# Filler matmuls on TensorE in the MLA attention head walk, to keep its clock up while it waits for PSUM tiles

A Trainium2 kernel in raw Bass, reviewed for correctness before it was run.

## The reference

~~~python
import math
import jax
import jax.numpy as jnp
from jax import lax
import numpy as np
D_MODEL = 1024
BATCH = 1
SEQ = 512
DEPTH = 4
CHUNK = 64
N_META = 16
N_MIXERS = 4
EPS = 1e-6
NEG_INF = -1e30
ROPE_BASE = 10000.0
Q_BLOCK = 128
MLA_HEADS = 8
MLA_NOPE = 128
MLA_ROPE = 64
MLA_V = 128
MLA_QK = MLA_NOPE + MLA_ROPE
MLA_Q_LORA = 384
MLA_KV_LORA = 256
HGRN_EXPAND = 128
HGRN_HEADS = D_MODEL // HGRN_EXPAND
HGRN_DK = HGRN_EXPAND
HGRN_DV = D_MODEL // HGRN_HEADS
HGRN_CHUNK = 16
S5_GROUP = 16
S5_GROUPS = D_MODEL // S5_GROUP
S5_STATE = 64
S5_DT_MIN = 1e-3
S5_DT_MAX = 1e-1
RET_HEADS = 4
RET_DK = D_MODEL // RET_HEADS
RET_DV = 2 * RET_DK
FFN_HIDDEN = 2816
CONV_WIDTH = 3
N_MLA_L = (DEPTH + 3) // 4
N_HGRN_L = (DEPTH + 2) // 4
N_S5_L = (DEPTH + 1) // 4
N_RET_L = DEPTH // 4
kernel_name = "chunk_causal_hybrid_trunk"
F32 = jnp.float32
def rms_norm(x, g):
    xf = x.astype(F32)
    y = xf * lax.rsqrt(jnp.mean(xf * xf, axis=-1, keepdims=True) + EPS)
    return (y * g.astype(F32)).astype(x.dtype)
def rope_tables(n_pos, dim):
    inv_freq = 1.0 / (ROPE_BASE ** (jnp.arange(0, dim, 2, dtype=F32) / dim))
    ang = jnp.arange(n_pos, dtype=F32)[:, None] * inv_freq[None, :]
    return jnp.cos(ang), jnp.sin(ang)
def apply_rope(x, cos, sin):
    half = x.shape[-1] // 2
    x1, x2 = x[..., :half], x[..., half:]
    c = cos[None, :, None, :].astype(x.dtype)
    s = sin[None, :, None, :].astype(x.dtype)
    return jnp.concatenate([x1 * c - x2 * s, x1 * s + x2 * c], axis=-1)
def pad_front(t, n):
    return jnp.pad(t, [(0, 0), (n, 0)] + [(0, 0)] * (t.ndim - 2))
def chunk_ids(n_pos):
    real = 1 + jnp.arange(n_pos - N_META, dtype=jnp.int32) // CHUNK
    return jnp.concatenate([jnp.zeros((N_META,), jnp.int32), real])
def mla_mixer(a, w_down, g_cq, g_ckv, w_uq, w_ukv, g_qhead, g_khead, w_o, cos, sin, cid):
    B, L, _ = a.shape
    H = MLA_HEADS
    down = a @ w_down
    c_q = rms_norm(down[..., :MLA_Q_LORA], g_cq)
    c_kv = rms_norm(down[..., MLA_Q_LORA:MLA_Q_LORA + MLA_KV_LORA], g_ckv)
    k_pe = down[..., MLA_Q_LORA + MLA_KV_LORA:]
    q = (c_q @ w_uq).reshape(B, L, H, MLA_QK)
    kv = (c_kv @ w_ukv).reshape(B, L, H, MLA_NOPE + MLA_V)
    k = jnp.concatenate(
        [kv[..., :MLA_NOPE], jnp.broadcast_to(k_pe[:, :, None, :], (B, L, H, MLA_ROPE))], axis=-1)
    v = kv[..., MLA_NOPE:]
    q = rms_norm(q, g_qhead)
    k = rms_norm(k, g_khead)
    q = jnp.concatenate([q[..., :MLA_NOPE], apply_rope(q[..., MLA_NOPE:], cos, sin)], axis=-1)
    k = jnp.concatenate([k[..., :MLA_NOPE], apply_rope(k[..., MLA_NOPE:], cos, sin)], axis=-1)
    scale = MLA_QK ** -0.5
    def attend(qb, kb, vb, mask):
        s = jnp.einsum("bqhd,bkhd->bhqk", qb, kb).astype(F32) * scale
        s = jnp.where(mask[None, None], s, NEG_INF)
        p = jax.nn.softmax(s, axis=-1).astype(vb.dtype)
        return jnp.einsum("bhqk,bkhd->bqhd", p, vb)
    o_meta = attend(q[:, :N_META], k[:, :N_META], v[:, :N_META], jnp.ones((N_META, N_META), bool))
    n_real = L - N_META
    n_blk = n_real // Q_BLOCK
    q_blk = q[:, N_META:].reshape(B, n_blk, Q_BLOCK, H, MLA_QK).transpose(1, 0, 2, 3, 4)
    cid_blk = cid[N_META:].reshape(n_blk, Q_BLOCK)
    o_real = lax.map(lambda args: attend(args[0], k, v, cid[None, :] <= args[1][:, None]),
                     (q_blk, cid_blk))
    o_real = o_real.transpose(1, 0, 2, 3, 4).reshape(B, n_real, H, MLA_V)
    o = jnp.concatenate([o_meta, o_real], axis=1).reshape(B, L, H * MLA_V)
    return o @ w_o
def gla_chunkwise(q, k, v, log_f, chunk):
    B, L, H, DK = q.shape
    DV = v.shape[-1]
    n_pad = (-L) % chunk
    NC = (L + n_pad) // chunk
    def to_chunks(t):
        return pad_front(t, n_pad).reshape(B, NC, chunk, H, t.shape[-1]).transpose(1, 0, 3, 2, 4)
    qc, kc, vc, gc = map(to_chunks, (q, k, v, log_f))
    G = jnp.cumsum(gc, axis=3)
    G_last = G[..., -1:, :]
    q_dec = qc * jnp.exp(G)
    k_inv = kc * jnp.exp(-G)
    k_tail = kc * jnp.exp(G_last - G)
    causal = jnp.tril(jnp.ones((chunk, chunk), bool))
    attn = jnp.where(causal, jnp.einsum("nbhid,nbhjd->nbhij", q_dec, k_inv), 0.0)
    o_intra = jnp.einsum("nbhij,nbhjv->nbhiv", attn, vc)
    def step(state, xs):
        qd, kt, vv, gl = xs
        o_inter = jnp.einsum("bhid,bhdv->bhiv", qd, state)
        state = state * jnp.exp(gl)[:, :, 0, :, None] + jnp.einsum("bhjd,bhjv->bhdv", kt, vv)
        return state, o_inter
    _, o_inter = lax.scan(step, jnp.zeros((B, H, DK, DV), F32), (q_dec, k_tail, vc, G_last))
    o = (o_intra + o_inter).transpose(1, 0, 3, 2, 4).reshape(B, NC * chunk, H, DV)
    return o[:, n_pad:]
def hgrn2_mixer(a, w_in, lb, g_o, w_o):
    B, L, _ = a.shape
    H = HGRN_HEADS
    q, f, i_in, g = jnp.split(a @ w_in, 4, axis=-1)
    q = jax.nn.silu(q.astype(F32))
    forget = lb + (1.0 - lb) * jax.nn.sigmoid(f.astype(F32))
    log_f = jnp.log(forget)
    k = 1.0 - forget
    shp = (B, L, H, HGRN_DK)
    o = gla_chunkwise(q.reshape(shp), k.reshape(shp),
                      i_in.astype(F32).reshape(B, L, H, HGRN_DV), log_f.reshape(shp), HGRN_CHUNK)
    o = rms_norm(o, g_o).reshape(B, L, H * HGRN_DV) * jax.nn.silu(g.astype(F32))
    return o.astype(a.dtype) @ w_o
def _complex_affine_combine(e1, e2):
    a1r, a1i, b1r, b1i = e1
    a2r, a2i, b2r, b2i = e2
    return (a2r * a1r - a2i * a1i,
            a2r * a1i + a2i * a1r,
            a2r * b1r - a2i * b1i + b2r,
            a2r * b1i + a2i * b1r + b2i)
def s5_mixer(a, lam_re, lam_im, log_dt, b_re, b_im, c_re, c_im, d_skip, w_glu):
    B, L, D = a.shape
    G, P, K, C = S5_GROUPS, S5_STATE, S5_GROUP, CHUNK
    lam_re, lam_im = lam_re.astype(F32), lam_im.astype(F32)
    b_re, b_im = b_re.astype(F32), b_im.astype(F32)
    c_re, c_im = c_re.astype(F32), c_im.astype(F32)
    dt = jnp.exp(log_dt.astype(F32))[:, None]
    mag = jnp.exp(lam_re * dt)
    abar_re = mag * jnp.cos(lam_im * dt)
    abar_im = mag * jnp.sin(lam_im * dt)
    den = lam_re * lam_re + lam_im * lam_im
    zoh_re = ((abar_re - 1.0) * lam_re + abar_im * lam_im) / den
    zoh_im = (abar_im * lam_re - (abar_re - 1.0) * lam_im) / den
    bbar_re = zoh_re[..., None] * b_re - zoh_im[..., None] * b_im
    bbar_im = zoh_re[..., None] * b_im + zoh_im[..., None] * b_re
    steps = (jnp.arange(C, dtype=F32) + 1.0)[:, None, None] * dt[None]
    pmag = jnp.exp(lam_re[None] * steps)
    pow_re = pmag * jnp.cos(lam_im[None] * steps)
    pow_im = pmag * jnp.sin(lam_im[None] * steps)
    n_pad = (-L) % C
    NC = (L + n_pad) // C
    u = pad_front(a.astype(F32), n_pad).reshape(B, NC, C, G, K).transpose(1, 0, 2, 3, 4)
    def step(carry, uc):
        xr0, xi0 = carry
        bu_re = jnp.einsum("bcgk,gpk->bcgp", uc, bbar_re)
        bu_im = jnp.einsum("bcgk,gpk->bcgp", uc, bbar_im)
        ar = jnp.broadcast_to(abar_re, bu_re.shape)
        ai = jnp.broadcast_to(abar_im, bu_im.shape)
        _, _, xr, xi = lax.associative_scan(_complex_affine_combine, (ar, ai, bu_re, bu_im), axis=1)
        xr = xr + pow_re * xr0[:, None] - pow_im * xi0[:, None]
        xi = xi + pow_re * xi0[:, None] + pow_im * xr0[:, None]
        y = jnp.einsum("bcgp,gkp->bcgk", xr, c_re) - jnp.einsum("bcgp,gkp->bcgk", xi, c_im)
        return (xr[:, -1], xi[:, -1]), y
    zeros = jnp.zeros((B, G, P), F32)
    _, y = lax.scan(step, (zeros, zeros), u)
    y = y.transpose(1, 0, 2, 3, 4).reshape(B, NC * C, D)[:, n_pad:]
    y = jax.nn.gelu(y + d_skip.astype(F32) * a.astype(F32))
    val, gate = jnp.split(y.astype(a.dtype) @ w_glu, 2, axis=-1)
    return val * jax.nn.sigmoid(gate)
def retention_mixer(a, w_in, gn_g, w_o, cos, sin):
    B, L, _ = a.shape
    H, DK, DV, C = RET_HEADS, RET_DK, RET_DV, CHUNK
    qk_w = H * DK
    q, k, v, g = jnp.split(a @ w_in, [qk_w, 2 * qk_w, 2 * qk_w + H * DV], axis=-1)
    q = apply_rope(q.reshape(B, L, H, DK), cos, sin).astype(F32)
    k = apply_rope(k.reshape(B, L, H, DK), cos, sin).astype(F32) * (DK ** -0.5)
    v = v.reshape(B, L, H, DV).astype(F32)
    n_pad = (-L) % C
    NC = (L + n_pad) // C
    def to_chunks(t):
        return pad_front(t, n_pad).reshape(B, NC, C, H, t.shape[-1]).transpose(1, 0, 3, 2, 4)
    qc, kc, vc = map(to_chunks, (q, k, v))
    log_gamma = jnp.log(1.0 - jnp.exp2(-5.0 - jnp.arange(H, dtype=F32)))
    pos = jnp.arange(C, dtype=F32)
    diff = pos[:, None] - pos[None, :]
    decay = jnp.where(diff >= 0, jnp.exp(diff[None] * log_gamma[:, None, None]), 0.0)
    scores = jnp.einsum("nbhid,nbhjd->nbhij", qc, kc) * decay
    o_intra = jnp.einsum("nbhij,nbhjv->nbhiv", scores, vc)
    q_decay = jnp.exp((pos[None, :] + 1.0) * log_gamma[:, None])[..., None]
    k_decay = jnp.exp((C - 1.0 - pos[None, :]) * log_gamma[:, None])[..., None]
    chunk_decay = jnp.exp(C * log_gamma)[:, None, None]
    def step(state, xs):
        qi, ki, vi = xs
        o_inter = jnp.einsum("bhid,bhdv->bhiv", qi * q_decay, state)
        state = state * chunk_decay + jnp.einsum("bhjd,bhjv->bhdv", ki * k_decay, vi)
        return state, o_inter
    _, o_inter = lax.scan(step, jnp.zeros((B, H, DK, DV), F32), (qc, kc, vc))
    o = (o_intra + o_inter).transpose(1, 0, 3, 2, 4).reshape(B, NC * C, H, DV)[:, n_pad:]
    mu = jnp.mean(o, axis=-1, keepdims=True)
    var = jnp.mean(jnp.square(o - mu), axis=-1, keepdims=True)
    o = ((o - mu) * lax.rsqrt(var + EPS)).reshape(B, L, H * DV)
    o = o * gn_g.astype(F32) * jax.nn.silu(g.astype(F32))
    return o.astype(a.dtype) @ w_o
def conv_glu_ffn(a, w_up, conv_w, conv_b, w_down):
    u = a @ w_up
    u = lax.conv_general_dilated(
        u, conv_w[:, None, :].astype(u.dtype), window_strides=(1,),
        padding=[(CONV_WIDTH - 1, 0)], dimension_numbers=("NWC", "WIO", "NWC"),
        feature_group_count=u.shape[-1]) + conv_b.astype(u.dtype)
    gate, val = jnp.split(u, 2, axis=-1)
    return (jax.nn.silu(gate) * val) @ w_down
def setup_inputs(seed: int = 0) -> dict:
    key = jax.random.key(seed)
    ks = iter(jax.random.split(key, 40))
    D = D_MODEL
    def nrm(shape, scale):
        return jax.random.normal(next(ks), shape, F32) * scale
    def gain(shape):
        return 1.0 + 0.02 * jax.random.normal(next(ks), shape, F32)
    n_a, n_b, n_c, n_d = N_MLA_L, N_HGRN_L, N_S5_L, N_RET_L
    return {
        "x": nrm((BATCH, SEQ, D), 1.0),
        "meta_tokens": nrm((N_META, D), 1.0),
        "norm_mix_g": gain((DEPTH, D)),
        "norm_ffn_g": gain((DEPTH, D)),
        "mla_w_down": nrm((n_a, D, MLA_Q_LORA + MLA_KV_LORA + MLA_ROPE), D ** -0.5),
        "mla_cq_norm_g": gain((n_a, MLA_Q_LORA)),
        "mla_ckv_norm_g": gain((n_a, MLA_KV_LORA)),
        "mla_w_uq": nrm((n_a, MLA_Q_LORA, MLA_HEADS * MLA_QK), MLA_Q_LORA ** -0.5),
        "mla_w_ukv": nrm((n_a, MLA_KV_LORA, MLA_HEADS * (MLA_NOPE + MLA_V)), MLA_KV_LORA ** -0.5),
        "mla_q_head_g": gain((n_a, MLA_QK)),
        "mla_k_head_g": gain((n_a, MLA_QK)),
        "mla_w_o": nrm((n_a, MLA_HEADS * MLA_V, D), (MLA_HEADS * MLA_V) ** -0.5),
        "hgrn_w_in": nrm((n_b, D, 4 * D), D ** -0.5),
        "hgrn_lb_logits": nrm((DEPTH, HGRN_HEADS * HGRN_DK), 0.1),
        "hgrn_o_norm_g": gain((n_b, HGRN_DV)),
        "hgrn_w_o": nrm((n_b, D, D), D ** -0.5),
        "s5_lam_re": -0.5 + nrm((n_c, S5_GROUPS, S5_STATE), 0.01),
        "s5_lam_im": jnp.pi * jnp.arange(S5_STATE, dtype=F32)[None, None, :] + nrm((n_c, S5_GROUPS, S5_STATE), 0.01),
        "s5_log_dt": jax.random.uniform(next(ks), (n_c, S5_GROUPS), F32,
                                        minval=math.log(S5_DT_MIN), maxval=math.log(S5_DT_MAX)),
        "s5_b_re": nrm((n_c, S5_GROUPS, S5_STATE, S5_GROUP), (2 * S5_GROUP) ** -0.5),
        "s5_b_im": nrm((n_c, S5_GROUPS, S5_STATE, S5_GROUP), (2 * S5_GROUP) ** -0.5),
        "s5_c_re": nrm((n_c, S5_GROUPS, S5_GROUP, S5_STATE), (2 * S5_STATE) ** -0.5),
        "s5_c_im": nrm((n_c, S5_GROUPS, S5_GROUP, S5_STATE), (2 * S5_STATE) ** -0.5),
        "s5_d": nrm((n_c, D), 1.0),
        "s5_w_glu": nrm((n_c, D, 2 * D), D ** -0.5),
        "ret_w_in": nrm((n_d, D, 2 * RET_HEADS * RET_DK + 2 * RET_HEADS * RET_DV), D ** -0.5),
        "ret_gn_g": gain((n_d, RET_HEADS * RET_DV)),
        "ret_w_o": nrm((n_d, RET_HEADS * RET_DV, D), (RET_HEADS * RET_DV) ** -0.5),
        "ffn_w_up": nrm((DEPTH, D, 2 * FFN_HIDDEN), D ** -0.5),
        "ffn_conv_w": nrm((DEPTH, CONV_WIDTH, 2 * FFN_HIDDEN), CONV_WIDTH ** -0.5),
        "ffn_conv_b": nrm((DEPTH, 2 * FFN_HIDDEN), 0.01),
        "ffn_w_down": nrm((DEPTH, FFN_HIDDEN, D), FFN_HIDDEN ** -0.5),
    }
def reference(x, meta_tokens, norm_mix_g, norm_ffn_g,
              mla_w_down, mla_cq_norm_g, mla_ckv_norm_g, mla_w_uq, mla_w_ukv, mla_q_head_g, mla_k_head_g, mla_w_o,
              hgrn_w_in, hgrn_lb_logits, hgrn_o_norm_g, hgrn_w_o,
              s5_lam_re, s5_lam_im, s5_log_dt, s5_b_re, s5_b_im, s5_c_re, s5_c_im, s5_d, s5_w_glu,
              ret_w_in, ret_gn_g, ret_w_o,
              ffn_w_up, ffn_conv_w, ffn_conv_b, ffn_w_down):
    B = x.shape[0]
    L = x.shape[1] + N_META
    h = jnp.concatenate(
        [jnp.broadcast_to(meta_tokens[None].astype(x.dtype), (B, N_META, D_MODEL)), x], axis=1)
    cid = chunk_ids(L)
    cos_a, sin_a = rope_tables(L, MLA_ROPE)
    cos_d, sin_d = rope_tables(L, RET_DK)
    lb_cum = jnp.cumsum(jax.nn.softmax(hgrn_lb_logits.astype(F32), axis=0), axis=0)
    lb_all = lb_cum - lb_cum[0:1]
    for i in range(DEPTH):
        m, j = i % N_MIXERS, i // N_MIXERS
        a = rms_norm(h, norm_mix_g[i])
        if m == 0:
            y = mla_mixer(a, mla_w_down[j], mla_cq_norm_g[j], mla_ckv_norm_g[j], mla_w_uq[j], mla_w_ukv[j],
                          mla_q_head_g[j], mla_k_head_g[j], mla_w_o[j], cos_a, sin_a, cid)
        elif m == 1:
            y = hgrn2_mixer(a, hgrn_w_in[j], lb_all[i], hgrn_o_norm_g[j], hgrn_w_o[j])
        elif m == 2:
            y = s5_mixer(a, s5_lam_re[j], s5_lam_im[j], s5_log_dt[j], s5_b_re[j], s5_b_im[j],
                         s5_c_re[j], s5_c_im[j], s5_d[j], s5_w_glu[j])
        else:
            y = retention_mixer(a, ret_w_in[j], ret_gn_g[j], ret_w_o[j], cos_d, sin_d)
        h = h + y.astype(h.dtype)
        f = conv_glu_ffn(rms_norm(h, norm_ffn_g[i]), ffn_w_up[i], ffn_conv_w[i], ffn_conv_b[i], ffn_w_down[i])
        h = h + f.astype(h.dtype)
    return h[:, N_META:]
_drawn_inputs = setup_inputs
def setup_inputs(seed=0):
    import zlib
    import numpy as np
    out = dict(_drawn_inputs(seed))
    spreads = {}
    factors = {'mla_cq_norm_g': 8.0,
     'mla_ckv_norm_g': 8.0,
     'mla_q_head_g': 8.0,
     'mla_k_head_g': 8.0,
     'hgrn_lb_logits': 25.715,
     'hgrn_o_norm_g': 135.689,
     's5_lam_re': 64.0,
     's5_lam_im': 21.824,
     's5_log_dt': 22.536,
     's5_b_re': 30.56,
     's5_b_im': 31.184,
     's5_c_re': 30.6,
     's5_c_im': 30.824,
     'ret_gn_g': 200.0,
     'ffn_conv_b': 21.432,
     'norm_ffn_g': 8.0,
     's5_d': 8.0,
     's5_w_glu': 7.538}
    for name, (base, spread) in spreads.items():
        noise = np.random.default_rng([zlib.crc32(name.encode()), seed]).standard_normal(out[name].shape)
        drawn = base * np.exp(spread * noise) if base else spread * noise
        out[name] = jnp.asarray(drawn.astype(out[name].dtype))
    for name, factor in factors.items():
        out[name] = (out[name] * factor).astype(out[name].dtype)
    return out
~~~

## The kernel before

This version passed the check below.

Parts that the change does not touch are left out, as marked.

~~~python
from contextlib import ExitStack
import concourse.bass as bass
from concourse import mybir
F32 = mybir.dt.float32
F32R = mybir.dt.float32r
ALU = mybir.AluOpType
ACT = mybir.ActivationFunctionType
AX = mybir.AxisListType
P = 128
D = 1024
DT = D // P
SEQ, META = 512, 16
T = SEQ + META
HALF = T // 2
DEPTH = 4
EPS = 1e-6
NEG = -1e30
BLK = 8
RING = 4
AHEAD = 3
QB = SEQ // P
QUARTER = T // 4
SUMS = 848
NEWTON = ["bits", "y0", "a0", "b0", "y1", "a1", "b1", "y2", "a2", "b2"]
RSQRT = ["mean"] + NEWTON + ["root"]
LAST = "root"
HEADS = 8
NOPE, ROPE, VDIM = 128, 64, 128
QK = NOPE + ROPE
QL, KVL = 384, 256
FFN = 2816
KT = FFN // P
DOWN = (8, 7, 7)
RH, RDK, RDV = 4, 256, 512
S5P = 64
SUBLAYERS = ["mla", "ffn0", "hgrn", "ffn1", "s5", "ffn2", "ret", "ffn3"]
MLA_TILES = 6 + 2 + 8 + 22 * 7 + 15 + DT
HGRN_TILES = 16 * HEADS + DT
S5_TILES = 2 * DT
RET_TILES = 12 + 3 * (24 + DT) + 12 + DT
LAST_TILES = {"ffn": 1 + 2 * KT, "mla": 1 + MLA_TILES - DT, "hgrn": 1 + HGRN_TILES - DT, "s5": S5_TILES - DT, "ret": 1 + RET_TILES - DT}
CONSTS = 48
# ... lines 43 to 67 left out
def trunk(nc, a, stages):
# ... lines 69 to 73 left out
    with ctx:
        def sem(name):
            return ctx.enter_context(nc.semaphore(name))
# ... lines 77 to 98 left out
        ones = sb("ones", [P, P])
        ident = sb("ident", [P, P])
        gains = sb("gains", [P, 2 * DEPTH, DT])
        convp = sb("convp", [P, 2 * KT, 4])
        work_at = hid_at + 8 * 2 * T * 4
        NW = (KT - 8) * 2
# ... lines 105 to 108 left out
        ps = ctx.enter_context(nc.psum_tensor("ps", [P, 4, 2, 512], F32))
# ... lines 110 to 131 left out
        def tile(g):
            return ps[:, g % 4, :, 0:HALF]
        def flat(g):
            return ps[:, g % 4].rearrange("p a b -> p (a b)")
        def halves(x):
# ... lines 137 to 177 left out
            return [(t[:, k, 0], t[:, k, 1]) for k in ks]
        def sums_pe(pe, g, col, srcs):
            for j, (src, rows) in enumerate(srcs):
                for q in range(4):
                    mm = pe.matmul(flat(g)[32 * q:32 * q + 32, col:col + QUARTER], ones[0:rows, 0:32],
                                   src[0:rows, q * QUARTER:(q + 1) * QUARTER],
                                   start=j == 0, stop=j == len(srcs) - 1, tile_position=(0, 32 * q))
            return mm
        def spread_pe(pe, g, root):
            for q in range(4):
                c = (q % 2) * QUARTER
                mm = pe.matmul(tile(g)[:, q // 2, c:c + QUARTER], pick[:, q:q + 1].broadcast_to([P, P]), root,
                               start=True, stop=True)
            return mm
        def mean_rsqrt(dve, g, cols, width, root, scratch, o, pre, r=0, free=None):
            n = len(cols) * QUARTER
            x, t, y = (scratch[:, k * n:(k + 1) * n] for k in range(3))
            def one(name, ins, wait=True):
                ins.then_inc(o.sem, o.one((pre, name)))
                if wait:
                    dve.wait_ge(o.sem, o.done((pre, name), r))
            for k, c in enumerate(cols):
                mean_of = width[k] if isinstance(width, tuple) else width
                ins = dve.tensor_scalar(x[:, k * QUARTER:(k + 1) * QUARTER], flat(g)[:, c:c + QUARTER], 1.0 / mean_of, EPS,
                                        ALU.mult, ALU.add)
                if k < len(cols) - 1:
                    one(f"mean{k}", ins, False)
            if free is not None:
                ins.then_inc(tile_free, 1)
                dve.wait_ge(tile_free, free)
            else:
                one("mean", ins)
            one("bits", dve.tensor_copy(y, x.bitcast(mybir.dt.int32)))
            one("y0", dve.tensor_scalar(y.bitcast(mybir.dt.int32), y, -0.5, 1597463007.0, ALU.mult, ALU.add))
            for k in range(3):
                one(f"a{k}", dve.scalar_tensor_tensor(t, y, -0.5, y, ALU.mult, ALU.mult))
                one(f"b{k}", dve.tensor_tensor(t, t, x, ALU.mult))
                if k < 2:
                    one(f"y{k + 1}", dve.scalar_tensor_tensor(y, t, 1.5, y, ALU.add, ALU.mult))
            one("root", dve.scalar_tensor_tensor(root, t, 1.5, y, ALU.add, ALU.mult), False)
        def norm_sum_pe(pe, n, g):
            pe.wait_ge(tail_sum.sem, tail_sum.done("summed", 8 * n + 7))
            pe.wait_ge(tile_free, g - 3)
            if n == 0:
                pe.wait_ge(consts, CONSTS)
            sums_pe(pe, g, SUMS, [(sqsum[:], P)]).then_inc(norm_pe_done.sem, norm_pe_done.one("sums"))
        def norm_spread_pe(pe, n, g):
            pe.wait_ge(norm_dve_done.sem, norm_dve_done.done(("n", LAST), n))
            spread_pe(pe, g, rstd[:, 0:QUARTER]).then_inc(norm_pe_done.sem, norm_pe_done.one("spread"))
        def first_tiles_pe(pe, n, u0, g):
            for t in range(first_tiles(n)):
                pe.wait_ge(lo_ready, u0 + t + 1)
                pe.wait_ge(tile_free, g + t - 2)
                project(pe, tile(g + 1 + t), (u0 + t) % RING, 0, split_tiles(xs, range(DT)), True, True, unit_done,
                        before={k: (tail_low.sem, tail_low.done("lo", 8 * n + k)) for k in range(DT) if t == 0})
                if t == first_tiles(n) - 2:
                    norm_sum_pe(pe, n, g)
            norm_spread_pe(pe, n, g)
        def first_tiles(n):
            return 2 if n else 3
        def norm_dve(dve, n, g, scratch=ub[:, 1, 2:]):
            dve.wait_ge(norm_pe_done.sem, norm_pe_done.done("sums", n))
            mean_rsqrt(dve, g, [SUMS], D, rstd[:, 0:QUARTER], scratch, norm_dve_done, "n", n)
            dve.memset(sqsum[:], 0.0).then_inc(sum_cleared, 1)
            dve.wait_ge(norm_pe_done.sem, norm_pe_done.done("spread", n))
            dve.tensor_copy(halves(rstd[:]), tile(g)).then_inc(tile_free, 1)
            dve.wait_ge(tile_free, g + 1)
        unsplit = [k for k, s in enumerate(stages) if s == "s5"]
        def gain_of(n, m, i):
            return gains[:, first + n, bass.ds(m + 4 * i, 1)]
        def tail_sum_(dve, n, m, i=0):
            r = 8 * n + m
            dve.wait_ge(tail_square.sem, tail_square.done("square", r + 4 * i))
            dve.wait_ge(sum_cleared, n + 1)
            if r:
                dve.wait_ge(tail_sum.sem, tail_sum.done("summed", r - 1 + 4 * i))
            dve.tensor_tensor(sqsum[:], sqsum[:], scr[:, 2 + m % 2], ALU.add)\
               .then_inc(tail_sum.sem, tail_sum.one("summed"))
        def tail_hi_(act, n, m, made, value, i=0):
            act.wait_ge(made, value)
            if n in unsplit:
# ... lines 259 to 299 left out
        def setup_of(n):
            return mixer[n].get("setup") if n in mixer else None
        def ffn_pe(pe, n, layer, u0, g0, last):
            x = split_tiles(xs, range(DT))
# ... lines 304 to 318 left out
            with pe.Fori(0, DT // 4) as i:
                for m in range(4):
                    pe.wait_ge(tile_free, gg + m - 3 + i * 4)
                    k0 = 0
                    for j, nb in enumerate(DOWN):
# ... lines 324 to 326 left out
                        if last:
                            project_real(pe, flat(gg + m), u % RING, x, j == 0, j == 2, unit_done, before)
                        else:
                            project(pe, tile(gg + m), u % RING, 0, x, j == 0, j == 2, unit_done, before)
                        k0 += nb
        def ffn_dve(dve, n, layer, u0, g0, last):
            norm_dve(dve, n, g0)
            gg = g0 + 1
            R = layer * (KT // 2)
# ... lines 336 to 364 left out
            def down(m, i):
                dve.wait_ge(unit_done, ug + 3 * m + 3 + i * 12)
                if last:
                    hm = h[:, m + 4 * i, META:T]
                    dve.tensor_tensor(hm, flat(gg + m)[:, 0:SEQ], hm, ALU.add).then_inc(tile_free, 1)
                else:
                    hm = h[:, m + 4 * i].rearrange("p (a b) -> p a b", a=2)
# ... lines 372 to 379 left out
        def ffn_act(act, n, layer, u0, g0, last):
            R = layer * (KT // 2)
# ... lines 382 to 414 left out
        def ffn_pool(pool, n, layer, u0, g0, last):
            R = layer * (KT // 2)
# ... lines 417 to 424 left out
                        pool.tensor_tensor(lo, scr[:, 3], hi.bitcast(F32), ALU.subtract)\
                            .then_inc(up_pool.sem, up_pool.one(("lo", j)))
            ug = u0 + 2 * KT
            if last:
                for u in range(ug + AHEAD, n_units):
                    split_unit(pool, u)
                return
            with pool.Fori(0, DT // 4) as i:
                for m in range(4):
                    for j in range(3):
                        split_unit(pool, ug + AHEAD + 3 * m + j, i, 12)
        MIX = {}
        def mla(n, u0, g0):
            if "mla" not in stages:
                return {}
            SCALE = QK ** -0.5
            parity = lambda k: [work[:, 10 * j + k] for j in range(2)]
            qn, qr, kn, kr = (parity(k) for k in range(4))
            vt = [work[:, 10 * j + 4:10 * j + 6].rearrange("p a b -> p (a b)") for j in range(2)]
            krot, sqkr, tab, misc = (work[:, k] for k in (6, 7, 8, 9))
            par, stat = misc[:, 0:16], misc[:, 16:96]
            sqn, sqr, rg, rt, vfm = (work[:, k] for k in range(20, 25))
            sqk = work[:, 17]
            fac = work[:, 16]
            scratch = work[:, 18:20].rearrange("p a b -> p (a b)")
            roots = work2[:, 10 * T:10 * T + 2 * QUARTER]
            prob = [work[:, 26 + k] for k in range(2)]
            pt = [scr[:, 2 * k:2 * k + 2].rearrange("p a b -> p (a b)") for k in range(2)]
            lat = [work[:, 20 + k] for k in range(6)]
            lsq = [work[:, 10 + k] for k in range(5)]
            lroots = work[:, 15, 0:2 * QUARTER]
            groups = ((0, 3, QL), (3, 5, KVL))
            SUM_Q, SUM_K = 512 + P, 512 + P + QUARTER
            G_Q, G_QR, G_K, G_KR = 5, 6, 7, 8
            P_SEQ = ["qn", "qr", "kn", "sum", "vv", "spreadq", "spreadk", "vt"]
            A_SEQ = [("S", 0), ("S", 1), ("T", 0), ("S", 2), ("O", 0), ("T", 1), ("S", 3), ("T", 2), ("S", 4),
                     ("O", 1), ("T", 3), ("O", 2), ("T", 4), ("O", 3), ("O", 4)]
            X_SEQ = [("S", 0), ("S", 1), "qn", ("T", 0), ("S", 2), "qr", ("O", 0), "kn", ("T", 1), ("S", 3), ("T", 2),
                     ("S", 4), "sum", ("O", 1), "vv", ("T", 3), ("O", 2), ("T", 4), "spreadq", "spreadk", "vt",
                     ("O", 3), ("O", 4)]
            def tile_of(seq, k):
                return k - (seq is X_SEQ and k >= seq.index("sum"))
            X_TILES = len(X_SEQ) - 1
            assert X_SEQ[X_SEQ.index("sum") - 1] == ("S", 4)
            gP = g0 + 1 + 6 + 2
            gX = gP + len(P_SEQ)
            uH = u0 + 6
            uO = uH + 2 * HEADS
            gO = gX + X_TILES * (HEADS - 1) + len(A_SEQ)
            assert gO + DT == g0 + 1 + MLA_TILES
            consts_in = sem("mla_consts")
            l_dve = Order(sem("mla_l_dve"), [("l", s) for s in ["mean0"] + RSQRT] + [("norm", 0), ("norm", 1)] +
                          [("lo", t) for t in range(3)] + [("norm", 3)] + [("lo", t) for t in (3, 4)] +
                          ["gain", "up", "down", "turned"])
            l_act = Order(sem("mla_l_act"), [("square", t) for t in range(6)] + [("hi", t) for t in range(5)])
            l_pe = Order(sem("mla_l_pe"), ["sums", "spread0", "spread1"])
            p_dve = Order(sem("mla_p_dve"), ["up", "down", "turned", "shared"] +
                          [("f", s) for s in ["mean0"] + NEWTON + ["root"]] +
                          ["qr", "kn", "kr", "vt"])
            p_act = Order(sem("mla_p_act"), ["sqqn", "sqqr", "sqkn"])
            p_pe = Order(sem("mla_p_pe"), ["qn", "kn", "sum", "spreadq", "spreadk", "vt"])
            a_dve = Order(sem("mla_a_dve"), [x for k, b in A_SEQ for x in
                                             {"S": ([("mask", b)] if b < QB else []) + [("max", b), ("bias", b)],
                                              "T": [], "O": []}[k] + ([("prob", b)] if k == "S" else [])])
            a_act = Order(sem("mla_a_act"), [({"S": "exp", "T": "copy", "O": "hi"}[k], b) for k, b in A_SEQ
                                             if (k, b) != ("T", QB)])
            a_pe = Order(sem("mla_a_pe"), A_SEQ)
            def rows(b):
                return P if b < QB else META
            def keys(b):
                return META + P * (b + 1) if b < QB else META
            def walk(head, project, attend, at_):
                for k, s in enumerate(P_SEQ):
                    project(s, 0, 0, 0, gP + tile_of(P_SEQ, k))
                with at_.Fori(0, (HEADS - 2) // 2) as i:
                    for j in range(2):
                        for k, s in enumerate(X_SEQ):
                            g = gX + X_TILES * j + tile_of(X_SEQ, k)
                            if isinstance(s, tuple):
                                attend(s, j, j, i, g)
                            else:
# ... lines 506 to 516 left out
            def pe_(pe):
# ... lines 518 to 524 left out
                        for k, (a0, a1, _) in enumerate(groups):
                            pe.wait_ge(l_act.sem, l_act.done(("square", a1 - 1)))
                            mm = sums_pe(pe, g0 + 7, (SUM_Q, SUM_K)[k], [(lsq[t], P) for t in range(a0, a1)])
                        mm.then_inc(l_pe.sem, l_pe.one("sums"))
                pe.wait_ge(l_dve.sem, l_dve.done(("l", LAST)))
                for k in range(2):
                    pe.wait_ge(tile_free, g0 + 4 + k)
                    spread_pe(pe, g0 + 7 + k, lroots[:, k * QUARTER:(k + 1) * QUARTER]).then_inc(l_pe.sem, l_pe.one(f"spread{k}"))
                lows = lambda ts: {k: (l_dve.sem, l_dve.done(("lo", t))) for k, t in enumerate(ts)}
                cq, ckv = split_tiles(xs, range(3)), split_tiles(xs, range(3, 5))
                def proj(s, j, h0, i, g):
                    if s != "sum" or g < gX:
                        pe.wait_ge(tile_free, g - 3 + i * W2)
                    u = uH + 2 * h0
                    if s == "qn":
                        pe.wait_ge(lo_ready, u + 1 + i * 4)
                        project(pe, tile(g), u % RING, 0, cq, True, True, p_pe.step(s), lows(range(3)) if g < gX else {})
                    elif s == "qr":
                        project(pe, tile(g), u % RING, 3, cq, True, True, unit_done)
                    elif s == "kn":
                        pe.wait_ge(lo_ready, u + 2 + i * 4)
                        project(pe, tile(g), (u + 1) % RING, 0, ckv, True, True, p_pe.step(s), lows((3, 4)) if g < gX else {})
                    elif s == "vv":
                        project(pe, tile(g), (u + 1) % RING, 2, ckv, True, True, unit_done)
                    elif s == "vt":
                        pe.wait_ge(tile_free, vv_at(g) + 1 + i * W2)
                        for b in range(QB):
                            pe.transpose(flat(g)[:, b * P:(b + 1) * P], vfm[:, META + b * P:META + (b + 1) * P], ident[:])
                        pe.transpose(flat(g)[0:META, 512:512 + P], vfm[:, 0:META], ident[:])\
                            .then_inc(p_pe.sem, p_pe.one("vt"))
                    elif s == "sum":
                        pe.wait_ge(p_act.sem, p_act.done("sqkn", h0) + i * 2 * len(p_act.names))
                        sums_pe(pe, g, SUM_Q, [(sqn, P), (sqr, ROPE)])
                        sums_pe(pe, g, SUM_K, [(sqk, P), (sqkr, ROPE)]).then_inc(p_pe.sem, p_pe.one("sum"))
                    else:
                        k = int(s == "spreadk")
                        pe.wait_ge(p_dve.sem, p_dve.done(("f", LAST), h0) + i * 2 * len(p_dve.names))
                        spread_pe(pe, g, roots[:, k * QUARTER:(k + 1) * QUARTER]).then_inc(p_pe.sem, p_pe.one(s))
                def attend(s, j, h0, i, g):
                    k, b = s
                    pe.wait_ge(tile_free, g - 3 + i * W2)
                    R, K = rows(b), keys(b)
                    q0 = META + b * P if b < QB else 0
                    if k == "S":
                        pe.wait_ge(p_dve.sem, p_dve.done("kr", h0) + i * 2 * len(p_dve.names))
                        for c0, c1 in ((0, min(K, 512)), (512, K)):
                            if c0 < c1:
                                pe.matmul(flat(g)[0:R, c0:c1], qn[j][:, q0:q0 + R], kn[j][:, c0:c1], start=True, stop=False)
                                mm = pe.matmul(flat(g)[0:R, c0:c1], qr[j][0:ROPE, q0:q0 + R], kr[j][0:ROPE, c0:c1],
                                               start=False, stop=True)
                    elif k == "T":
                        pe.wait_ge(a_dve.sem, a_dve.done(("prob", b), h0) + i * 2 * len(a_dve.names))
                        for t in range(b + 1 if b < QB else 0):
                            pe.transpose(flat(g)[:, t * P:t * P + R], prob[b % 2][0:R, META + t * P:META + (t + 1) * P],
                                         ident[0:R, 0:R])
                        if b < QB:
                            mm = pe.transpose(flat(g)[0:META, 512:512 + R], prob[b % 2][0:R, 0:META], ident[0:R, 0:R])
                        else:
                            mm = pe.matmul(flat(g)[:, 512:512 + R], prob[b % 2][0:R, 0:P], ident[0:R, 0:R],
                                           start=True, stop=True)
                    else:
                        pe.wait_ge(p_dve.sem, p_dve.done("vt", h0) + i * 2 * len(p_dve.names))
                        pe.wait_ge(tile_free, t_at(g, b) + 1 + i * W2)
                        for t in range(b + 1 if b < QB else 0):
                            pe.matmul(flat(g)[:, 0:R], vt[j][:, t * P:(t + 1) * P], pt[b % 2][:, t * P:t * P + R],
                                      start=t == 0, stop=False)
                        mm = pe.matmul(flat(g)[:, 0:R], vt[j][0:META, 512:512 + P], pt[b % 2][0:META, 512:512 + R],
                                       start=b == QB, stop=True)
                    mm.then_inc(a_pe.sem, a_pe.one(s))
                walk(None, proj, attend, pe)
                pe.wait_ge(tile_free, gO)
                out_pe(pe, uO, gO, split_tiles(hid, range(HEADS)))
            def vv_at(g):
                if g < gX:
                    return g - (P_SEQ.index("vt") - P_SEQ.index("vv"))
                return g - (X_SEQ.index("vt") - X_SEQ.index("vv"))
            def t_at(g, b):
                if g >= gX + X_TILES * (HEADS - 1):
                    return g - (A_SEQ.index(("O", b)) - A_SEQ.index(("T", b)))
                return g - (tile_of(X_SEQ, X_SEQ.index(("O", b))) - tile_of(X_SEQ, X_SEQ.index(("T", b))))
            def dve_(dve):
# ... lines 606 to 632 left out
                def proj(s, j, h0, i, g):
# ... lines 634 to 648 left out
                    elif s == "vt":
                        dve.wait_ge(p_pe.sem, p_pe.done("vt", h0) + i * 2 * len(p_pe.names))
                        dve.tensor_copy(vt[j][:, 0:512], flat(g)[:, 0:512]).then_inc(p_dve.sem, p_dve.one("vt"))
                        dve.tensor_copy(vt[j][0:META, 512:512 + P], flat(g)[0:META, 512:512 + P]).then_inc(tile_free, 1)
                    elif s == "sum":
                        if g < gX:
# ... lines 655 to 672 left out
                def attend(s, j, h0, i, g):
                    k, b = s
                    R, K = rows(b), keys(b)
                    A2 = 2 * len(a_dve.names)
                    if k == "S":
                        st = stat[0:R, 8 * b:8 * b + 4]
                        dve.wait_ge(a_pe.sem, a_pe.done(s, h0) + i * 2 * len(a_pe.names))
                        if b < QB:
                            dve.memset(flat(g)[0:64, K - 64:K], NEG).then_inc(a_dve.sem, a_dve.one(("mask", b)))
                            dve.wait_ge(a_dve.sem, a_dve.done(("mask", b), h0) + i * A2)
                        dve.reduce_max(st[:, 0:1], flat(g)[0:R, 0:K], AX.X).then_inc(a_dve.sem, a_dve.one(("max", b)))
                        dve.wait_ge(a_dve.sem, a_dve.done(("max", b), h0) + i * A2)
                        dve.tensor_scalar(st[:, 1:2], st[:, 0:1], -SCALE, None, ALU.mult)\
# ... lines 686 to 696 left out
                    elif k == "T":
                        dve.wait_ge(a_pe.sem, a_pe.done(s, h0) + i * 2 * len(a_pe.names))
                        if b < QB:
                            dve.wait_ge(a_act.sem, a_act.done(("copy", b), h0) + i * 2 * len(a_act.names))
                        dve.tensor_copy(pt[b % 2][0:META, 512:512 + R], flat(g)[0:META, 512:512 + R]).then_inc(tile_free, 1)
                    else:
                        q0 = META + b * P if b < QB else 0
                        dve.wait_ge(a_act.sem, a_act.done(("hi", b), h0) + i * 2 * len(a_act.names))
                        hi = hid[:, bass.ds(h0 + 2 * i, 1), 0, q0:q0 + R].rearrange("p a b -> p (a b)")
                        lo = hid[:, bass.ds(h0 + 2 * i, 1), 1, q0:q0 + R].rearrange("p a b -> p (a b)")
                        dve.tensor_tensor(lo, flat(g)[:, 0:R], hi.bitcast(F32), ALU.subtract).then_inc(tile_free, 1)
                walk(None, proj, attend, dve)
                out_dve(dve, n + 1, uO, gO)
# ... lines 710 to 715 left out
            def act_(act):
# ... lines 717 to 746 left out
                def attend(s, j, h0, i, g):
                    k, b = s
                    R, K = rows(b), keys(b)
                    if k == "S":
                        st = stat[0:R, 8 * b:8 * b + 4]
                        act.wait_ge(a_dve.sem, a_dve.done(("bias", b), h0) + i * 2 * len(a_dve.names))
                        act.wait_ge(a_pe.sem, PROB_READ(b, h0) + i * 2 * len(a_pe.names))
                        act.activation(prob[b % 2][0:R, 0:K], flat(g)[0:R, 0:K], ACT.Exp, bias=st[:, 1:2], scale=SCALE,
                                       accum_out=st[:, 2:3]).then_inc(a_act.sem, a_act.one(("exp", b)))
                    elif k == "T" and b < QB:
                        act.wait_ge(a_pe.sem, a_pe.done(s, h0) + i * 2 * len(a_pe.names))
                        act.activation(pt[b % 2][:, 0:P * (b + 1)], flat(g)[:, 0:P * (b + 1)], ACT.Copy)\
                            .then_inc(a_act.sem, a_act.one(("copy", b)))
                    elif k == "O":
                        q0 = META + b * P if b < QB else 0
                        act.wait_ge(a_pe.sem, a_pe.done(s, h0) + i * 2 * len(a_pe.names))
                        hi = hid[:, bass.ds(h0 + 2 * i, 1), 0, q0:q0 + R].rearrange("p a b -> p (a b)")
                        act.activation(hi, flat(g)[:, 0:R], ACT.Copy).then_inc(a_act.sem, a_act.one(("hi", b)))
                walk(None, proj, attend, act)
                out_act(act, n + 1, uO, gO)
# ... lines 767 to 778 left out
        def hgrn(n, u0, g0):
            C, NC = 16, T // 16
# ... lines 781 to 794 left out
            P_SEQ = ["f", "e1", "e2", "q", "e3", "i", "e4", "g", "e5"]
            A_SEQ = ["VK", "M", "OM", ("S", 0), ("S", 1), ("O", 0), ("S", 2), ("O", 1), ("S", 3), ("O", 2), ("O", 3),
                     "sq", "Q", "N", "F"]
            X_SEQ = ["VK", "M", "f'", "OM", ("S", 0), "e1'", "e2'", "q'", ("S", 1), ("O", 0), ("S", 2), ("O", 1), ("S", 3),
                     "ri'", ("O", 2), ("O", 3), "sq", "rg'", "e3'", "e4'", "Q", "i'", "g'", "N", "F", "e5'"]
            NO_TILE = ("e1", "e2", "e3", "e4", "e5", "ri", "rg", "sq", "Q", "F")
# ... lines 801 to 809 left out
            PER = gX1 - gX
# ... lines 811 to 814 left out
            UNIT_OF = {"f": 0, "q": 1, "i": 2, "g": 3}
            SPLIT = 3
            ROUNDED = {"ri": "i", "rg": "g"}
# ... lines 818 to 842 left out
            def pe_(pe):
# ... lines 844 to 862 left out
                def output(b, r, i, g):
                    f = flat(g)
                    c = slice(META + b * P, META + (b + 1) * P)
                    pe.wait_ge(tile_free, g - 3 + i * PER)
# ... lines 867 to 871 left out
                def attend(s, r, i, g):
# ... lines 873 to 882 left out
                    pe.wait_ge(tile_free, g - 3 + i * PER)
                    f = flat(g)
                    if s == "VK":
                        pe.wait_ge(p_dve.sem, p_dve.done("k128", r + i))
                        pe.wait_ge(p_act.sem, p_act.done("k128m", r + i))
                        pe.wait_ge(tile_free, g - 1 + i * PER)
                        for b in range(QB):
                            c = slice(META + b * P, META + (b + 1) * P)
                            pe.transpose(f[:, b * P:(b + 1) * P], b_["vfm"][:, c], ident[:])
                        for b in range(QB):
                            c = slice(META + b * P, META + (b + 1) * P)
                            mm = pe.transpose(f[:, 512 + b * P:512 + (b + 1) * P], b_["k128"][:, c], ident[:])
                    elif s == "M":
                        pe.transpose(f[0:META, 0:P], b_["vfm"][:, 0:META], ident[:])
                        pe.transpose(f[0:META, P:2 * P], b_["k128"][:, 0:META], ident[:])
                        mm = pe.matmul(f[0:META, 256:256 + META], b_["kinv"][:, 0:META], b_["q16"][:, 0:META],
                                       start=True, stop=True)
# ... lines 900 to 922 left out
            def dve_(dve):
# ... lines 924 to 946 left out
                def tt(out, x, y, op, name, o=p_dve):
                    dve.tensor_tensor(out, x, y, op).then_inc(o.sem, o.one(name))
                def v(name, count):
                    return b_[name][:, META:].rearrange("p (a b c) -> p a b c", b=2, c=count)
                def proj(s, r, i, g):
                    R = r + i
# ... lines 953 to 1002 left out
                def attend(s, r, i, g):
                    R = r + i
                    f = flat(g)
                    if s == "VK":
                        dve.wait_ge(a_act.sem, a_act.done("vt", R))
# ... lines 1008 to 1061 left out
            def act_(act):
# ... lines 1063 to 1068 left out
                def f(out, x, func, name, o=p_act, **kw):
                    act.activation(out, x, func, **kw).then_inc(o.sem, o.one(name))
                def v(name, count):
                    return b_[name][:, META:].rearrange("p (a b c) -> p a b c", b=2, c=count)
                def proj(s, r, i, g):
                    R = r + i
# ... lines 1075 to 1100 left out
                def attend(s, r, i, g):
                    R = r + i
                    if s == "VK":
                        act.wait_ge(a_pe.sem, a_pe.done(s, R))
                        f(vt[:, 0:512], flat(g)[:, 0:512], ACT.Copy, "vt", a_act)
                    elif s == "sq":
                        act.wait_ge(a_dve.sem, a_dve.done("o3", R))
# ... lines 1108 to 1130 left out
        def s5(n, u0, g0):
            if "s5" not in stages:
                return {}
            NPAIR, C = D // 32, 4
            NC = T // C
            Q = 4
# ... lines 1137 to 1142 left out
            U = [take(T) for _ in range(2)] + [rstd[:]]
            R = [take(T).rearrange("p (q n) -> p q n", q=Q) for _ in range(2)]
            b_in, c_in = (take(2 * NPAIR * 16).rearrange("p (c a s) -> p c a s", c=2, s=16) for _ in range(2))
            FT = take(2 * Q * P).rearrange("p (c q s) -> p c q s", c=2, q=Q)
            Fp = take(2 * Q * C * 32).rearrange("p (c q m s) -> p c q m s", c=2, q=Q, m=C)
            EP = [take(2 * Q * (C + 1) * 32).rearrange("p (c q m s) -> p c q m s", c=2, q=Q, m=C + 1) for _ in range(2)]
            KT = [take(Q * P).rearrange("p (q s) -> p q s", q=Q) for _ in range(2)]
# ... lines 1150 to 1161 left out
            V = ps[:, pair_v:pair_v + 2].rearrange("p a b c -> p (a b) c")
            ft_bank, k_bank = ps[:, pair_f, 0], ps[:, pair_f, 1]
            Y = ps[:, g0 % 4]
            rstd_v = V[:, :, 2 * NC:3 * NC]
            TAB = 3 * NC
# ... lines 1167 to 1169 left out
            mag4 = sn
            def table(row, k, count):
                return ub[:, row, 2 + NPAIR * k:2 + NPAIR * (k + count)].rearrange("p (m a) -> p m a", a=NPAIR)
            t1 = ub[:, 1, 2:2 + NPAIR]
            pre, pni, pnr = (table(1, 1 + 5 * k, 5) for k in range(3))
# ... lines 1175 to 1177 left out
            TWO_PI, TWO_PI_A, PI_BELOW = 6.283185307179586, 6.28125, 3.1415925
            ROUND = 12582912.0
# ... lines 1180 to 1182 left out
            EXP = ["k", "int", "ra", "rb", "clamp", "two"] + [f"p{k}" for k in range(8)]
            PIECES = [(lv, 0) for lv in range(5)] + [(5, k) for k in range(2)] + [(6, k) for k in range(4)] + [(7, 0)]
            SETUP = [("dt", x) for x in EXP] + ["x"] + [("mag", x) for x in EXP] + \
# ... lines 1186 to 1207 left out
            def pe_(pe):
# ... lines 1209 to 1211 left out
                def transposes(t, c):
# ... lines 1213 to 1216 left out
                    for q in range(Q):
                        mm = pe.transpose(ft_bank[:, q * P:(q + 1) * P], Fp[:, c, q].rearrange("p m s -> p (m s)"), ident[:])
                    mm.then_inc(ft_pe, 1)
                def lags(t):
# ... lines 1221 to 1226 left out
                    for q in range(Q):
                        for c in range(2):
                            pe.matmul(k_bank[0:32, q * P:(q + 1) * P], Fp[:, c, q, 0],
                                      EP[t % 2][:, c, q, 0:C].rearrange("p m s -> p (m s)"), start=c == 0, stop=False,
                                      tile_position=(0, 0))
                        mm = pe.matmul(k_bank[0:32, q * P:q * P + 32], ident[:, 0:32], skip[:, Q * t + q],
                                       start=False, stop=True, tile_position=(0, 0))
                    mm.then_inc(k_pe, 1)
# ... lines 1235 to 1377 left out
            SHARE = {0: PIECES[0:3], 1: PIECES[3:5], 2: PIECES[5:7], 3: PIECES[7:9], 4: PIECES[9:11], 5: PIECES[11:12]}
            def setup_turns(dve, m):
                for lv, k in SHARE.get(m, ()):
                    N, at_ = (1 << lv, 1 << lv) if lv < 7 else (NC - P, P)
                    rows = NPAIR // max(1, N // 16) if lv < 7 else NPAIR
# ... lines 1383 to 1639 left out
        def ret(n, u0, g0):
# ... lines 1641 to 1657 left out
            PROJ = ["q0", "q1", "k0", "k1"] + [f"v{t}" for t in range(4)] + [f"g{t}" for t in range(4)]
            UNIT = {s: k for k, s in enumerate(PROJ)}
            HEAD = ["VA", "VB", "VM", "SM", "S01", "S23", "q0'", "q1'", "O0", "O1", "O2", "O3", "k0'", "k1'", "MEAN",
                    "v0'", "v1'", "v2'", "VAR", "v3'", "g0'", "g1'", "g2'", "g3'"]
            ALONE = [s for s in HEAD if s[-1] != "'"]
            PER = len(HEAD) + DT
            assert PER % 4 == 0
            END = ["VA", "VB", "VM", "SM", "S01", "S23", "w0", "w1", "O0", "O1", "O2", "O3", "w2", "MEAN", "w3", "w4", "w5",
# ... lines 1666 to 1704 left out
            def pe_(pe):
# ... lines 1706 to 1718 left out
                def attend(s, r, i, g, seq):
                    R = r + i
                    pe.wait_ge(tile_free, g - 3 + i * PER)
                    f = flat(g)
                    if s in ("VA", "VB"):
                        for b in range(2):
                            blk = b + 2 * (s == "VB")
                            for t in range(4):
                                mm = pe.transpose(f[:, b * 512 + t * P:b * 512 + (t + 1) * P],
                                                  vfm[t][:, META + blk * P:META + (blk + 1) * P], ident[:])
                    elif s == "VM":
                        for t in range(4):
                            mm = pe.transpose(f[0:META, t * P:(t + 1) * P], vfm[t][:, 0:META], ident[:])
                    elif s == "SM":
                        pe.wait_ge(p_dve.sem, p_dve.done("k2", R))
# ... lines 1734 to 1773 left out
            def dve_(dve):
# ... lines 1775 to 1788 left out
                def proj(s, r, i, u, g):
                    R = r + i
                    dst = {"q0": ra, "q1": rb, "k0": ra, "k1": rb}.get(s)
                    if dst is None:
                        dst = (vfm if s[0] == "v" else gate)[int(s[1])]
# ... lines 1794 to 1803 left out
                def attend(s, r, i, g, seq):
                    R = r + i
                    f = flat(g)
                    dve.wait_ge(a_pe.sem, a_pe.done(s, R))
                    if s in ("VA", "VB"):
# ... lines 1809 to 1884 left out
            def act_(act):
# ... lines 1886 to 1903 left out
                def attend(s, r, i, g, seq):
                    R = r + i
                    if s in ("VA", "VB"):
                        act.wait_ge(a_pe.sem, a_pe.done(s, R))
                        f(vtok[:, 2 * (s == "VB")], flat(g)[:, 0:512], ACT.Copy, s)
                        if s == "VA" and r == 0:
                            act.wait_ge(p_dve.sem, p_dve.done("k2", R))
# ... lines 1911 to 1947 left out
        def _(sp):
            sp.dma_start(gains[:], a["gains"]).then_inc(gains_in, 16)
            for m in range(DT):
                sp.dma_start(h[:, m], a["h0"][m * P:(m + 1) * P]).then_inc(h_in[m], 16)
                if m % 2 == 0:
                    load_unit(sp, m // 2)
            for name, t in (("ones", ones), ("pick", pick), ("ident", ident)):
                sp.dma_start(t[:], a[name]).then_inc(consts, 16)
            laps = n_units // RING
# ... lines 1957 to 2080 left out
def _s5_arrays(z):
    import numpy as np
    G, NPAIR, K = D // 16, D // 32, 16
# ... lines 2084 to 2118 left out
HOST_UNITS = {"mla": _mla_units, "hgrn": _hgrn_units, "s5": _s5_units,
              "ret": _ret_units}
HOST_ARRAYS = {"mla": _mla_arrays, "hgrn": _hgrn_arrays, "s5": _s5_arrays,
               "ret": _ret_arrays}
DEBUG = False
def _blocks(w):
    import numpy as np
    K, M = w.shape
# ... lines 2127 to 2153 left out
def arrays(z, stages, h0):
    import numpy as np
    f = lambda v: np.ascontiguousarray(v, dtype=np.float32)
    r = {"stream": f(np.stack(_stream(stages, z))), "h0": f(h0),
         "ones": f(np.ones((P, P))), "ident": f(np.eye(P)),
         "pick": f(np.arange(P)[:, None] == 32 * np.arange(4)[None])}
    g = [_cols(np.asarray(z[k])[n]) for n in range(DEPTH) for k in ("norm_mix_g", "norm_ffn_g")]
# ... lines 2161 to 2170 left out
def kernel(**inputs):
# ... lines 2172 to 2179 left out
    a = {k: nc.dram_tensor("in_" + k, v.shape, _mybir.dt.from_np(v.dtype), kind="ExternalInput").ap()
         for k, v in given.items()}
    a["out"] = nc.dram_tensor("out_0", (D, SEQ), F32, kind="ExternalOutput").ap()
# ... lines 2183 to 2186 left out
~~~

## The change

The change keeps TensorE busy in the places of the MLA head loop where it would otherwise idle on a semaphore, so that the array's activity-gated clock does not fall back to half rate. A helper, `fill_pause`, issues a few identity-by-identity matmuls whose result nobody reads. `HEAD_PAUSE` gives the number for three attention steps: the first score block, the third probability transpose and the last one. The products go to columns 768:896 of the step's own PSUM tile, beyond the columns that scores, transposes and outputs use, and they are issued ahead of the step's tile wait so that they fill the wait itself.

~~~diff
--- before.py
+++ after.py
@@ -214,8 +214,11 @@
                 one(f"b{k}", dve.tensor_tensor(t, t, x, ALU.mult))
                 if k < 2:
                     one(f"y{k + 1}", dve.scalar_tensor_tensor(y, t, 1.5, y, ALU.add, ALU.mult))
             one("root", dve.scalar_tensor_tensor(root, t, 1.5, y, ALU.add, ALU.mult), False)
+        def fill_pause(pe, out, count):
+            for _ in range(count):
+                pe.matmul(out, ident[:], ident[:], start=True, stop=True)
         def norm_sum_pe(pe, n, g):
             pe.wait_ge(tail_sum.sem, tail_sum.done("summed", 8 * n + 7))
             pe.wait_ge(tile_free, g - 3)
             if n == 0:
@@ -461,8 +464,9 @@
                      ("O", 1), ("T", 3), ("O", 2), ("T", 4), ("O", 3), ("O", 4)]
             X_SEQ = [("S", 0), ("S", 1), "qn", ("T", 0), ("S", 2), "qr", ("O", 0), "kn", ("T", 1), ("S", 3), ("T", 2),
                      ("S", 4), "sum", ("O", 1), "vv", ("T", 3), ("O", 2), ("T", 4), "spreadq", "spreadk", "vt",
                      ("O", 3), ("O", 4)]
+            HEAD_PAUSE = {("S", 0): 5, ("T", 2): 11, ("T", 4): 3}
             def tile_of(seq, k):
                 return k - (seq is X_SEQ and k >= seq.index("sum"))
             X_TILES = len(X_SEQ) - 1
             assert X_SEQ[X_SEQ.index("sum") - 1] == ("S", 4)
@@ -561,8 +565,9 @@
                         pe.wait_ge(p_dve.sem, p_dve.done(("f", LAST), h0) + i * 2 * len(p_dve.names))
                         spread_pe(pe, g, roots[:, k * QUARTER:(k + 1) * QUARTER]).then_inc(p_pe.sem, p_pe.one(s))
                 def attend(s, j, h0, i, g):
                     k, b = s
+                    fill_pause(pe, flat(g)[:, 768:896], HEAD_PAUSE.get(s, 0))
                     pe.wait_ge(tile_free, g - 3 + i * W2)
                     R, K = rows(b), keys(b)
                     q0 = META + b * P if b < QB else 0
                     if k == "S":
~~~

## The check

The check is the build for the chip, then a run in the instruction-level simulator with its race detector on. The run must end, and the outputs must be finite and agree with the reference within bounds. The ways it can end:

A. it passes
B. a data race: two accesses to the same memory (SBUF, PSUM or DRAM) that nothing orders, a PSUM bank conflict among them
C. a semaphore race: a wait that different increments can meet, or an increment or clear that is not ordered with a wait and can change what the wait sees
D. deadlock or hang: instructions wait on each other for ever, whether the build finds the cycle, the simulator stops, or the run times out
E. NaN or inf turns up in an output or on the way
F. wrong values: finite, but they differ from the reference by more than the check allows
G. a read of memory that was never written or still holds another tile's data, or an access out of bounds
H. the build refuses the kernel: no space, an operand or instruction that the hardware rules do not allow, or a check of the builder such as low-precision accumulation
I. the chip stops the program with an error

## The review, before the run

**What the new matmuls touch.** They read `ident` and write `flat(g)[:, 768:896]`, which is the second bank of slot `g % 4`. They are issued before `pe.wait_ge(tile_free, g - 3 + i * W2)`. That wait is the line that says tile g-4, the previous holder of the slot, has been drained. So for each filled step the question is who held tile g-4, whether its readers touch the second bank, and whether an earlier TensorE wait already covers it.

**Tile numbers in X_SEQ** (one lower from "sum" on): S0 0, S1 1, qn 2, T0 3, S2 4, qr 5, O0 6, kn 7, T1 8, S3 9, T2 10, S4 and sum 11, O1 12, vv 13, T3 14, O2 15, T4 16, spreadq 17, spreadk 18, vt 19, O3 20, O4 21. X_TILES is 22.

**T2 in the loop (tile 10).** Tile 6 is O0, read only as `flat(g)[:, 0:R]`, which is the first bank. The second bank last belonged to qn (tile 2), and O0's own wait covered that. Safe.

**T4 in the loop (tile 16).** Tile 12 is O1, also first bank only. T1 (tile 8) was freed before it. Safe.

**Last head, A_SEQ.** T2 is tile 7 and follows S2 at tile 3, with K = 16 + 384 = 400 columns, first bank only. T4 is tile 12 and follows S4 at tile 8, with 16 columns. Both are safe.

**S0 of the first head.** Tile gX-4 is gP+4, which is "vv". The "vt" step already waited `tile_free` for `vv_at(g) + 1` = gP+5. Safe.

**S0 of every later head.** This is tile 22 counted from the lap before, so the holder is tile 18, spreadk. `spread_pe` fills `tile(g)`, and HALF is 264, so the tile occupies flat columns 0..263 and 512..775. Quarter q=3 lands in 644..775. Those values are the per-position key factors, so a consumer must read them all from PSUM. That consumer is in the left-out part of the DVE `proj`, and it releases the tile only afterwards.

The waits TensorE passes between spreadk and this S0 are:
- vt: `tile_free` at 16 and at 14.
- O3: 17, and T3's tile at 15.
- O4: 18, and T4's tile at 17.

The value 18 covers tiles up to 17, spreadq. Tile 18 needs 19, and that is exactly the wait that now comes after the filler.

The `p_dve.done("vt", h0)` wait in the O steps is for the head being attended, so it was met a lap earlier. The `kr` wait of S0 also comes after the filler. Nothing orders the five matmuls after the read of spreadk.

The overlap is by byte as well as by bank: 768..775 belong to both, which are positions 520..527 of the spread factor. The PSUM page of the Trainium skill says a TensorE write and an engine read on one bank and quadrant must be kept apart whatever their columns, so a clean column choice alone would not have cured this.

Timing favours an actual overlap too. O4 is released when spreadq is freed, and it is a single small matmul. The filler then starts while VectorE is on spreadk. The first occurrence is head 1 (j=1, i=0), then each later head, including the A_SEQ head.

**Accumulation flags.** The filler uses `start=True`, which clears written-bits in its bank. No open group of tile g exists yet, and in the three safe cases the old tile has no open group there. Fine.

**Semaphore counts.** The filler increments nothing, and no wait value changed. There is no new deadlock or semaphore race.

**Build rules and inputs.** The operands are 128×128 F32, the output is 128 columns within one bank, and `ident` is loaded long before. Fine.

**Values.** Columns 768:896 of tile g itself are not read by S (at most 528) or T (at most 640). Only the spreadk factors can be damaged, and the race detector should report that first.

The least trustworthy place is `fill_pause(...)` ahead of the tile wait for `("S", 0)`.

A 4%, B 91%, C 1%, D 1%, E 0.5%, F 1.5%, G 0.5%, H 0.5%, I 0%.

Forecast: B

## The result

The version failed with a data race.

~~~text
PsumBankConflict: PSUM bank conflict (core 0): DVE READ(ps) and the earlier PE WRITE(ps) both use PSUM bank 7, partitions 0-31, and nothing orders them: the earlier instruction is PE instruction #567 and engine DVE is only synchronized with PE instructions through #552. Two engines may not access one 2048-byte PSUM bank within the same 32-partition quadrant at the same time, reads included and whether or not their bytes overlap (here partitions 0-127 on PE and 0-127 on DVE): the bank is one single-ported RAM per partition and the hardware does not arbitrate. On trn2 the NEFF runs to completion and NRT reports TRAINIUM_NC_ERROR_TYPE_PSUM_COLLISION (NRT_EXEC_COMPLETED_WITH_ERR, code 1004), a colliding read can return corrupted data and a colliding Activation or DVE write is mostly dropped; measured for every pairing of a PE write, an Activation read or write and a DVE read or write in one block, clean across quadrants and across banks. Order the two with a semaphore wait, or put them on different banks. (neuron-cc's scheduler fences such pairs, in a pass concourse does not run; Tile serializes the accesses to each PSUM bank.)
Prior Instruction I-899 :  PE Matmult out=[dt.float32@ps_set+3840:[[4096, 128], [1, 128]]] in=[dt.float32@ident_60_set:[[128, 128], [1, 128]], dt.float32@ident_60_set:[[128, 128], [1, 128]]] start_tensor_calc=True stop_tensor_calc=True tile_size=(128, 128) tile_position=(0, 0) 
Current Instruction I-11942 : DVE TensorCopy wait:S[mla_p_pe]>=R[DVE_tmp_11939] out=[dt.float32@work_63_set+8448:[[14784, 128], [1, 528]]] in=[dt.float32@ps_set+3072:[[4096, 128], [512, 2], [1, 264]]]  update:S[tile_free]++1
~~~

## The repair

A later version passed the same check. Against the failing version:

~~~diff
--- before.py
+++ after.py
@@ -459,19 +459,18 @@
             groups = ((0, 3, QL), (3, 5, KVL))
             SUM_Q, SUM_K = 512 + P, 512 + P + QUARTER
             G_Q, G_QR, G_K, G_KR = 5, 6, 7, 8
             P_SEQ = ["qn", "qr", "kn", "sum", "vv", "spreadq", "spreadk", "vt"]
             A_SEQ = [("S", 0), ("S", 1), ("T", 0), ("S", 2), ("O", 0), ("T", 1), ("S", 3), ("T", 2), ("S", 4),
                      ("O", 1), ("T", 3), ("O", 2), ("T", 4), ("O", 3), ("O", 4)]
             X_SEQ = [("S", 0), ("S", 1), "qn", ("T", 0), ("S", 2), "qr", ("O", 0), "kn", ("T", 1), ("S", 3), ("T", 2),
                      ("S", 4), "sum", ("O", 1), "vv", ("T", 3), ("O", 2), ("T", 4), "spreadq", "spreadk", "vt",
                      ("O", 3), ("O", 4)]
-            HEAD_PAUSE = {("S", 0): 5, ("T", 2): 11, ("T", 4): 3}
             def tile_of(seq, k):
                 return k - (seq is X_SEQ and k >= seq.index("sum"))
             X_TILES = len(X_SEQ) - 1
             assert X_SEQ[X_SEQ.index("sum") - 1] == ("S", 4)
             gP = g0 + 1 + 6 + 2
             gX = gP + len(P_SEQ)
             uH = u0 + 6
             uO = uH + 2 * HEADS
             gO = gX + X_TILES * (HEADS - 1) + len(A_SEQ)
@@ -560,19 +559,22 @@
                         pe.wait_ge(p_act.sem, p_act.done("sqkn", h0) + i * 2 * len(p_act.names))
                         sums_pe(pe, g, SUM_Q, [(sqn, P), (sqr, ROPE)])
                         sums_pe(pe, g, SUM_K, [(sqk, P), (sqkr, ROPE)]).then_inc(p_pe.sem, p_pe.one("sum"))
                     else:
                         k = int(s == "spreadk")
                         pe.wait_ge(p_dve.sem, p_dve.done(("f", LAST), h0) + i * 2 * len(p_dve.names))
                         spread_pe(pe, g, roots[:, k * QUARTER:(k + 1) * QUARTER]).then_inc(p_pe.sem, p_pe.one(s))
                 def attend(s, j, h0, i, g):
                     k, b = s
-                    fill_pause(pe, flat(g)[:, 768:896], HEAD_PAUSE.get(s, 0))
+                    if s == ("S", 0) and g > gX:
+                        fill_pause(pe, flat(g - 1)[:, 512:512 + P], 5)
+                    elif s in (("T", 2), ("T", 4)):
+                        fill_pause(pe, flat(g)[:, 512:512 + P], 11 if b == 2 else 3)
                     pe.wait_ge(tile_free, g - 3 + i * W2)
                     R, K = rows(b), keys(b)
                     q0 = META + b * P if b < QB else 0
                     if k == "S":
                         pe.wait_ge(p_dve.sem, p_dve.done("kr", h0) + i * 2 * len(p_dve.names))
                         for c0, c1 in ((0, min(K, 512)), (512, K)):
                             if c0 < c1:
                                 pe.matmul(flat(g)[0:R, c0:c1], qn[j][:, q0:q0 + R], kn[j][:, c0:c1], start=True, stop=False)
                                 mm = pe.matmul(flat(g)[0:R, c0:c1], qr[j][0:ROPE, q0:q0 + R], kr[j][0:ROPE, c0:c1],
~~~

## Which parts matter

Each of these was run through the same check:

- only the part of the repair at lines 569 to 569 (from `fill_pause(pe, flat(g)[:, 768:896], HEAD_PAUSE.get(s, 0))`) of the failing version: passed the check

## Why

**The fault.** The failing version places `fill_pause(pe, flat(g)[:, 768:896], HEAD_PAUSE.get(s, 0))` before `pe.wait_ge(tile_free, g - 3 + i * W2)`. That wait tells TensorE that tile g-4, the previous holder of slot `g % 4`, has been read out. The filler therefore writes into a slot that may still belong to tile g-4. That columns 768:896 are unused by tile g says nothing about the old holder.

**Which step.** Counted from gX, tile numbers in X_SEQ put "spreadk" at 18, "vt" at 19, O3 at 20, O4 at 21 and the next head's S0 at 22. So S0 of the next head takes the slot of "spreadk". The `tile_free` waits that TensorE passes in between reach:
- 16 and 14 in "vt";
- 17 and 15 in O3;
- 18 and 17 in O4.

Release of tile 18 needs the value 19. Only S0's own wait asks for that, and the filler precedes it.

**The message.** The read is `ps_set+3072:[[4096, 128], [512, 2], [1, 264]]`, which is slot 3, flat columns 0..263 and 512..775. Its output starts at `work_63_set+8448`, and 8448 / 528 = 16, which is `fac = work[:, 16]`. It waits on `mla_p_pe` and then increments `tile_free`, so it is the copy of a spread tile.

Relative to gX, the filled steps of the loop body lie at 0, 10, 16, 22, 32 and 38. All are even, while "spreadq" lies at 17 and 39. Of the filled steps after the loop, T2 of the last head, at 161, is the one odd tile, and its old holder is S2. So the reader is "spreadk". The write is `ps_set+3840` = 3072 + 768, in bank 7. The two share flat columns 768..775 as well as the bank.

VectorE is synchronized through #552 and the write is #567, fifteen later. After the last "spreadk" matmul come five transposes in "vt", five matmuls in O3 and one in O4, eleven in all. If the numbering counts only matmuls and transposes, #567 is the fourth of S0's five fillers.

**The repair.** The new lines at the call site decide. Applied alone to the failing version, that part passed. For S0 it writes `flat(g - 1)[:, 512:512 + P]`. Tile g-1 is O4, which is read only as `flat(g)[:, 0:R]`, in the first bank. The second bank of that slot last belonged to tile 17, "spreadq", and O4's wait for 18 already covers it. This is a real ordering, not a silenced check.

The guard `g > gX` matters because the tile before the first S0 is "vt", whose second bank is read (`flat(g)[0:META, 512:512 + P]`). As j = 0 in the loop body always gives g = gX, the guard drops the S0 filler for that half of the loop body on every trip.

The new columns for T2 and T4 stay in the same bank as before. In the loop the old holders there are O0 and O1, read only in the first bank, so those fills were already safe. Removing `HEAD_PAUSE` is clean-up: the passing partial run kept it.

**Not settled.** The partial run did not separate the S0 branch from the T branch. That only S0 was at fault rests on the bank count. The value of g0 is not shown. Slot 3 points to the "spreadk" of j = 0 and the S0 of j = 1 only if g0 is a multiple of four. No run above tells whether the fillers gain any time.

## On a chip

Yes, when the filler meets or precedes the read: the PSUM page of the Trainium skill says that a TensorE write and a VectorE read on one bank and quadrant at once raise `PSUM_COLLISION` (status 1004) and that the read mostly returns wrong data. Without a collision in time, a filler that lands first replaces columns 768..775 with values of the identity product, by the code, so the factors of positions 520..527 would be wrong. No chip run is shown.

## The review in hindsight

The review forecast B and named the place. The deciding step was to list the `tile_free` values that TensorE passes between "spreadk" and the next S0: "The value 18 covers tiles up to 17, spreadq. Tile 18 needs 19, and that is exactly the wait that now comes after the filler."

It also asked of the old holder, and not of the new tile alone, which columns and which bank were in use. That gave the shared columns 768..775. It inferred a reader in left-out lines that takes the whole spread tile and frees it only afterwards. The tool's TensorCopy, with its `update:S[tile_free]++1`, confirms this.

One detail differs slightly. The review expected the filler to start "while VectorE is on spreadk"; the report lists the filler's write as the earlier of the two and the read as the later. The missing order is the same.

Its clearance of T2 and T4 agrees with the repair, which leaves those fills in the same bank.

## What to carry to other kernels

When a write is moved ahead of the wait that frees its slot, find the slot's previous holder and the highest free count the engine has already waited for. Check that this count, or another wait the engine has already passed, covers every access by another engine to the same bank and quadrant, those of earlier holders included. Columns that the new tile leaves unused say nothing about the old tile, and PSUM must be judged by bank and quadrant. Do the count for every step that gets the new write: here two of three steps had a holder read only in the other bank, and one did not.
